# A change to a kernel

A Trainium2 kernel in raw Bass. Each change is traced through the code before it is run; then its result is given, and at the end why.

## The inputs

From the reference program:

~~~python
D_MODEL = 1024
BATCH = 1
SEQ = 256
DEPTH = 1
CHUNK = 64
CONV_A_GROUPS = 8
CONV_A_GROUP_DIM = D_MODEL // 16
CONV_A_DIM = CONV_A_GROUPS * CONV_A_GROUP_DIM
CONV_A_WIDTH = 3
DN_HEADS = 4
DN_HEAD_DIM = D_MODEL // 8
DN_DIM = DN_HEADS * DN_HEAD_DIM
DN_CONV_WIDTH = 4
MIX_DIM = CONV_A_DIM + DN_DIM
IN_PROJ_DIM = 3 * CONV_A_DIM + 4 * DN_DIM + 2 * DN_HEADS
N_GROUPS = 4
EXPERTS_PER_GROUP = 8
N_EXPERTS = N_GROUPS * EXPERTS_PER_GROUP
TOP_K = 2
EXPERT_FF = D_MODEL // 2
MOE_BLOCK = 128
EPS = 1e-6
DEPTH_2 = 2
N_EVEN = (DEPTH_2 + 1) // 2
N_ODD = DEPTH_2 // 2
RET_HEADS = 4
RET_DV = D_MODEL // 2 // RET_HEADS
RET_DK = RET_DV
ROPE_BASE = 10000.0
GLA_HEADS = 4
GLA_DV = D_MODEL // 2 // GLA_HEADS
GLA_DK = GLA_DV // 2
GLA_RANK = 16
GLA_TAU = 16.0
AB_IN = sum(AB_SIZES)
HGRN_DK = 128
HGRN_HEADS = D_MODEL // HGRN_DK
HGRN_DV = D_MODEL // HGRN_HEADS
C_IN = 4 * D_MODEL
D_FF = ((8 * D_MODEL // 3 + 255) // 256) * 256
N_EXPERTS_2 = 8
_drawn_inputs = setup_inputs
def setup_inputs(seed=0):
    out = dict(first_inputs(seed))
    for name, value in second_inputs(seed + 1).items():
        if name != "x":
            out[name + "_2"] = value
    return out
def setup_inputs(seed=0):
    import zlib
    import numpy as np
    out = dict(_drawn_inputs(seed))
    spreads = {}
    factors = {'norm_mix_g_2': 2.91,
     'norm_ffn_g_2': 9.13,
     'final_norm_g_2': 8.076,
     'gla_b_a2_2': 4.074,
     'ret_norm_g_2': 22.853,
     'gla_norm_g_2': 8.0,
     'hgrn_lb_logits_2': 8.0,
     'hgrn_norm_g_2': 30.417}
    for name, (base, spread) in spreads.items():
        noise = np.random.default_rng([zlib.crc32(name.encode()), seed]).standard_normal(out[name].shape)
        drawn = base * np.exp(spread * noise) if base else spread * noise
        out[name] = __import__('jax').numpy.asarray(drawn.astype(out[name].dtype))
    for name, factor in factors.items():
        out[name] = (out[name] * factor).astype(out[name].dtype)
    return out
~~~

## The kernel

This version passes the check below. Parts that the changes do not touch are left out, as marked.

~~~python
from contextlib import ExitStack
import concourse.bass as bass
from concourse import mybir
import numpy as np
F32 = mybir.dt.float32
F32R = mybir.dt.float32r
I32 = mybir.dt.int32
ALU = mybir.AluOpType
ACT = mybir.ActivationFunctionType
AX_X = mybir.AxisListType.X
EXP_LN = "natural_log_exp_and_others"
P = 128
T = 256
NT = T // P
D = 1024
# ... lines 16 to 19 left out
HC = H4 * T
# ... lines 21 to 30 left out
LEVELS = (32, 16, 8, 4, 2, 1)
# ... lines 32 to 35 left out
C_RET = C_LEVEL + len(LEVELS) * P
# ... lines 37 to 61 left out
def constants():
# ... lines 63 to 71 left out
    for n, s in enumerate(LEVELS):
# ... lines 73 to 96 left out
    def step(self):
        self.n += 1
        return self.sem, 1
    def name(self, what):
        assert (self.label, what) not in self.found, (self.label, what)
        self.found[self.label, what] = self.n
    def at(self, what):
        return self.sem, self.known[self.label, what] if self.known else 1
    def last(self, back=0):
        return self.sem, self.n - back
def program(nc, known, A):
    found = {}
    ctx = ExitStack()
    with ctx:
# ... lines 111 to 116 left out
        def two_views(name, shape, cuts):
            with ExitStack() as parts:
                rounded = [parts.enter_context(nc.sbuf_tensor(f"{name}_r{n}", [P, size], F32R))
                           for n, size in enumerate(cuts)]
# ... lines 121 to 125 left out
        small = sb("small", [P, SMALLS])
        ones = sb("ones", [P, P])
        zero1 = sb("zero1", [P, 4])
        ARENA = 20700
        ARENA_CUTS = [2400, 7984, 10240]
        arena, arena_r = two_views("arena", [P, ARENA], ARENA_CUTS)
        trips = sb("trips", [P, 2], I32)
        expert_of = sb("expert_of", [P, 8], I32)
        psum = ctx.enter_context(nc.psum_tensor("psum", [P, 8, 512], F32))
        eye = consts[:, C_EYE:C_EYE + P]
        group_ones = consts[:, C_GROUP:C_GROUP + P]
        causal = consts[:, C_CAUSAL:C_CAUSAL + P]
        before = consts[:, C_BEFORE:C_BEFORE + P]
        def level_mask(n):
            return consts[:, C_LEVEL + n * P:C_LEVEL + (n + 1) * P]
        def param(name, n=1, at=0):
            return small[:, SMALL[name] + at:SMALL[name] + at + n]
        def carve(at, n):
            assert at + n <= ARENA
            return arena[:, at:at + n]
        def carve_r(at, n):
            part = 0
            while at >= ARENA_CUTS[part]:
                at -= ARENA_CUTS[part]
                part += 1
            assert at + n <= ARENA_CUTS[part]
            return arena_r[part][:, at:at + n]
        def bank(b, n=1):
            return psum[:, b:b + n, :].rearrange("p b c -> p (b c)")
        def quarter(ap, r):
# ... lines 156 to 161 stand in the diff
            return mask.unsqueeze(1).to_broadcast([P, n, P])
        def blocks(ap):
            return ap.rearrange("p (n i) -> p n i", i=P)
        loaded_small = sem("loaded_small")
        loaded_consts = sem("loaded_consts")
        loaded_x = [sem(f"loaded_x_{r}") for r in range(4)]
        landed = {part: [sem(f"{part}_landed_{s}") for s in range(SLOTS)]
                  for part in ("one", "two")}
        gate_up_landed = [[sem(f"moe1_gate_up_landed_{s}_{half}") for half in range(2)] for s in range(4)]
        down_landed = [sem(f"moe1_down_landed_{x}") for x in range(2)]
        loaded_positions = sem("loaded_positions")
        out_written = sem("out_written")
        stages = ("mix1", "route1", "mix2", "ffn", "hgrn", "route2", "final")
        V = {s: steps(f"{s}_vector") for s in stages}
        S = {s: steps(f"{s}_scalar") for s in stages}
        E = {s: steps(f"{s}_tensor") for s in stages}
        G = {s: steps(f"{s}_pool") for s in stages}
        moe_sems = {}
        for m in ("moe1", "moe2"):
            moe_sems[m] = {w: sem(f"{m}_{w}") for w in (
                "gate_done", "up_done", "silu_done", "hidden_done", "hiddenT_done", "hiddenT_kept",
                "down_done", "y_kept", "shareT_done", "shareT_kept", "spread_done", "spread_added",
                "gathered", "gathered_kept", "pick_ready", "share_ready", "start")}
        moe2_used, y_more_kept = sem("moe2_used"), sem("moe2_y_more_kept")
        landed2 = [sem(f"moe2_landed_{s}") for s in range(SLOTS2)]
        def cols(w, c0, n=512):
            return w[:, c0:c0 + n].rearrange("(k p) n -> p k n", p=P), KC, n
        def rows(w, r0, k):
            return w[r0:r0 + k * P, :].rearrange("(k p) n -> p k n", p=P), k, D
        w_in, w_out = A["w_in"][0], A["w_out"][0]
# ... lines 192 to 207 left out
        for half in range(2):
# ... lines 209 to 222 left out
        def piece_used(name):
            stage = ("mix1" if name in order["one"] else "ffn" if name.startswith("ffn") else
                     "hgrn" if name[0] == "h" or name.startswith("out3") else "mix2")
            return E[stage].at(f"{name}_1")
# ... lines 227 to 245 left out
        def _(sp):
# ... lines 247 to 311 left out
            def moe2_load(e, at):
# ... lines 313 to 315 left out
                if what == "d":
                    quarter, half = n // 2, n % 2
                    size = Q // P * D // 2
                    r0 = c0 + quarter * Q
                    src = wd2[e, r0:r0 + Q, :].rearrange("e (p c) n -> p (e c n)", p=P)[:, half * size:(half + 1) * size]
                else:
                    size = 4 * Q
                    src = (wg2 if what == "g" else wu2)[e, n * P:(n + 1) * P, c0:c0 + size].rearrange("e p n -> p (e n)")
                sp.dma_start(chunk(at)[:, 0:size], src).then_inc(landed2[at % SLOTS2], 16)
# ... lines 325 to 383 left out
        def normed(dve, st, after=lambda r: None):
# ... lines 385 to 400 left out
        def tokens_hi(act, st):
            for r in range(4):
                act.wait_ge(*V[st].at(f"h{r}"))
                nc.scalar.activation(quarter(tok[0], r), quarter(hT, r), ACT.Copy).then_inc(*S[st].step())
# ... lines 405 to 409 left out
        def tokens_lo(dve, st):
            for r in range(4):
                dve.wait_ge(*S[st].at(f"tok_hi{r}"))
                nc.vector.tensor_tensor(quarter(tok[1], r), quarter(hT, r), quarter(tok[0], r).bitcast(F32),
                                        ALU.subtract).then_inc(*V[st].step())
# ... lines 415 to 430 left out
        def weights_hi_of(act, st, part, name, quarters, before=None):
# ... lines 432 to 434 left out
            for q in quarters:
# ... lines 436 to 438 left out
                nc.scalar.activation(w_hi[:, :, c], w[:, :, c], ACT.Copy).then_inc(*S[st].step())
                S[st].name(f"{name}_hi{q}")
        def weights_lo_of(eng, steps_of, st, part, name, quarters=range(4)):
            w = ring[:, slot_of(part, name), :].rearrange("p (k n) -> p k n", n=512)
            lo = ring_r[slot_of(part, name)][:, :].rearrange("p (k n) -> p k n", n=512)
            for q in quarters:
                eng.wait_ge(*S[st].at(f"{name}_hi{q}"))
                c = slice(q * P, (q + 1) * P)
                eng.tensor_tensor(lo[:, :, c], w[:, :, c], w_hi[:, :, c].bitcast(F32), ALU.subtract)\
                    .then_inc(*steps_of[st].step())
                steps_of[st].name(f"{name}_lo{q}")
        def lo_ready(st, name, q):
            return (V if name == "q" and q < 2 else G)[st].at(f"{name}_lo{q}")
        def project_first(pe, st, part, name, between=lambda: None):
            lo = ring_r[slot_of(part, name)][:, :].rearrange("p (k n) -> p k n", n=512)
            b0 = 2 * (proj_count[0] % 2)
            proj_count[0] += 1
            for half in range(2):
# ... lines 457 to 461 left out
                first_product(pe, st, lambda n: bank(b0 + half)[:, n * T:(n + 1) * T], (w_hi, lo),
# ... lines 463 to 466 left out
        def project(pe, st, part, name, free, quarters=range(4)):
            lo = ring_r[slot_of(part, name)][:, :].rearrange("p (k n) -> p k n", n=512)
            b0 = 2 * (proj_count[0] % 2)
            proj_count[0] += 3 in quarters
            for q in quarters:
# ... lines 472 to 475 left out
                pe.wait_ge(*G[st].at(f"{name}_lo{q}"))
                c = slice(q * P, (q + 1) * P)
                for k in range(KC):
                    mm = three(bank(b0 + half)[:, j * T:(j + 1) * T], (w_hi[:, k, c], lo[:, k, c]),
# ... lines 480 to 484 left out
            return b0
        def project_rows(pe, st, part, name, free, quarters=range(4)):
            lo = ring_r[slot_of(part, name)][:, :].rearrange("p (k n) -> p k n", n=512)
            b0 = 2 * (proj_count[0] % 2)
            proj_count[0] += 3 in quarters
            for half in sorted({q // 2 for q in quarters}):
                pe.wait_ge(*G[st].at(f"{name}_lo{2 * half + 1}"))
                c = slice(half * 256, (half + 1) * 256)
                for t in range(NT):
# ... lines 494 to 496 left out
                    ts = slice(t * P, (t + 1) * P)
                    for k in range(KC):
                        mm = three(bank(b0 + t)[:, c], (tok[0][:, k, ts], tok[1][:, k, ts]),
# ... lines 500 to 505 left out
            return b0
# ... lines 507 to 579 left out
        m1_X, m1_Y, m1_U = (carve(3120 + 3 * HC + 3072 + HC * n, HC) for n in range(3))
# ... lines 581 to 587 left out
        def mixer1_tensor(pe):
# ... lines 589 to 615 left out
            for h in range(H4):
                for t in range(NT):
                    mm = nc.tensor.matmul(inst(bank(4, 2), h, t), gv[:, h, t:t + 1].to_broadcast([P, P]), causal,
# ... lines 619 to 635 left out
            for h in range(H4):
                for t in range(NT):
                    mm = nc.tensor.matmul(inst(bank(4, 2), h, t), bv[:, h, t:t + 1].to_broadcast([P, P]), eye,
# ... lines 639 to 643 left out
            for h in range(H4):
                for t in range(NT):
                    mm = nc.tensor.matmul(inst(bank(6, 2), h, t), inst(m1_k, h, t), inst(m1_kb, h, t),
# ... lines 647 to 649 left out
            for h in range(H4):
                for t in range(NT):
                    mm = nc.tensor.matmul(inst(bank(4, 2), h, t), inst(m1_k, h, t), inst(m1_q, h, t),
                                          start=True, stop=True)
            mm.then_inc(*e.step())
            e.name("AT")
            proj("z", (0, 1))
            pe.wait_ge(*s.at("ya_sq"))
            for half in range(2):
                mm = nc.tensor.matmul(bank(2 + half), group_ones, m1_sq[0][:, half * 512:(half + 1) * 512],
                                      start=True, stop=True)
            mm.then_inc(*e.step())
            e.name("ya_sum")
            proj("z", (2, 3))
            pe.wait_ge(*s.at("z_1"))
            pe.wait_ge(*s.at("ya_ln"))
            for h in range(H4):
                for t in range(NT):
                    mm = nc.tensor.transpose(inst(bank(0, 2), h, t), inst(m1_k, h, t), eye)
            mm.then_inc(*e.step())
            e.name("krow")
            for h in range(H4):
                for t in range(NT):
                    mm = nc.tensor.transpose(inst(bank(2, 2), h, t), inst(m1_v, h, t), eye)
            mm.then_inc(*e.step())
            e.name("vrow")
            pe.wait_ge(*v.at("Y0"))
            pe.wait_ge(*v.at("AT"))
            for h in range(H4):
                for t in range(NT):
                    mm = nc.tensor.transpose(inst(bank(4, 2), h, t), inst(m1_Y, h, t), eye)
            mm.then_inc(*e.step())
            e.name("X0")
# ... lines 683 to 696 stand in the diff
                if n == 1:
                    pe.wait_ge(*v.at("kvrows"))
                    pe.wait_ge(*v.at("AT"))
                for half in range(2):
                    pe.wait_ge(*s.at(f"U{n}_{half}"))
# ... lines 702 to 711 stand in the diff
            for h in range(H4):
                for t in range(NT):
                    mm = nc.tensor.matmul(inst(bank(2, 2), h, t), inst(m1_Y, h, t), inst(m1_vb, h, t),
                                          start=True, stop=True)
            mm.then_inc(*e.step())
            e.name("u")
            for h in range(H4):
                for t in range(NT):
                    mm = nc.tensor.matmul(inst(bank(0, 2), h, t), inst(m1_kbg, h, t), inst(m1_Y, h, t),
                                          start=True, stop=True)
            mm.then_inc(*e.step())
            e.name("wT")
            pe.wait_ge(*s.at("wT"))
            pe.wait_ge(*v.at("u"))
            pe.wait_ge(*v.at("qd"))
            out = OutProjection(pe, st, "one", "out1", m1_ycat, range(4), [v.at("ya_out")])
            for c in range(NCH):
                t, off = c // 2, (c % 2) * CH
                if c:
                    pe.wait_ge(*v.at(f"S{c - 1}"))
                    for h in range(H4):
                        mm = nc.tensor.matmul(bank(4)[:, h * P:(h + 1) * P], inst(m1_wT, h, t),
                                              m1_S[(c - 1) % 2][:, h * P:(h + 1) * P], start=True, stop=True)
                    mm.then_inc(*e.step())
                    e.name(f"vp{c}")
                    out.fill(1)
                    pe.wait_ge(*v.at(f"vn{c}"))
                if c < NCH - 1:
                    kd = (m1_kd, m1_kd2)[c % 2]
                    for h in range(H4):
                        mm = nc.tensor.matmul(bank(5)[:, h * P:(h + 1) * P], inst(kd, h, t), inst(m1_u, h, t),
# ... lines 743 to 745 left out
                for h in range(H4):
# ... lines 747 to 750 left out
                    mm = nc.tensor.matmul(o, inst(m1_u, h, t), inst(m1_AT, h, t)[:, off:off + CH],
# ... lines 752 to 762 left out
        def mixer1_scalar(act):
# ... lines 764 to 784 left out
            def keep(name, out, func=ACT.Copy, rounded=0):
                b0 = 2 * (PROJ1.index(name) % 2)
                for half in range(2):
# ... lines 788 to 790 left out
                    nc.scalar.activation(out(half), bank(b0 + half).rearrange("p (b t) -> p b t", t=T),
# ... lines 792 to 814 left out
            act.wait_ge(*v.at("gdiff"))
            nc.scalar.activation(m1_g[:, 64:80], m1_g[:, 64:80], ACT.Exp).then_inc(*s.step())
            s.name("gexp")
            act.wait_ge(*v.at("DT_raw"))
            nc.scalar.activation(m1_DT, m1_DT, ACT.Exp).then_inc(*s.step())
            s.name("DT")
            keep("a_c", lambda half: two(m1_ac, half))
            for n, (w, out) in enumerate((("q", m1_AT), ("k", m1_vb))):
                act.wait_ge(*e.at(f"{w}_sum"))
                nc.scalar.activation(out, bank(4 + 2 * n, 2), ACT.Ln, bias=eps_col).then_inc(*s.step())
                act.wait_ge(*s.last())
                nc.scalar.activation(out, out, ACT.Exp, scale=-0.5).then_inc(*s.step())
                s.name(f"{w}_rstd")
            keep("a_b", lambda half: two(m1_ab, half))
            act.wait_ge(*v.at("ya"))
            nc.scalar.activation(m1_sq[0], m1_ycat[:, 0:HC], ACT.Square).then_inc(*s.step())
            s.name("ya_sq")
            act.wait_ge(*e.at("ya_sum"))
            nc.scalar.activation(m1_ac, bank(2, 2), ACT.Ln, bias=eps_col, scale=1.0 / CH).then_inc(*s.step())
            s.name("ya_ln")
            act.wait_ge(*s.last())
            nc.scalar.activation(m1_ac, m1_ac, ACT.Exp, scale=-0.5).then_inc(*s.step())
            s.name("ya_rstd")
            keep("z", lambda half: two(m1_sz, half), ACT.Silu)
            act.preload_act_table_set(EXP_LN)
            act.wait_ge(*e.at("X0"))
            nc.scalar.activation(m1_X, bank(4, 2), ACT.Copy).then_inc(*s.step())
            s.name("X0")
            for n in range(1, len(LEVELS)):
                for half in range(2):
# ... lines 845 to 852 stand in the diff
            s.name("wT")
            act.wait_ge(*e.at(f"o{NCH - 1}"))
            nc.scalar.activation(m1_sq[1], bank(6, 2), ACT.Square).then_inc(*s.step())
            s.name("o_sq")
            act.wait_ge(*e.at("o_sum"))
            nc.scalar.activation(m1_X, bank(4, 2), ACT.Ln, bias=eps_col, scale=1.0 / P).then_inc(*s.step())
            act.wait_ge(*s.last())
            nc.scalar.activation(m1_X, m1_X, ACT.Exp, scale=-0.5).then_inc(*s.step())
            s.name("o_rstd")
        def mixer1_pool(pool):
            st = "mix1"
            g, v = G[st], V[st]
            pool.wait_ge(*v.at("q_lo0"))
            weights_lo_of(nc.gpsimd, G, st, "one", "q", (2, 3))
            for name in PROJ1[1:-2]:
                weights_lo_of(nc.gpsimd, G, st, "one", name)
            pool.wait_ge(loaded_consts, 16)
            for n in range(1, len(LEVELS)):
                if n == 1:
                    pool.wait_ge(*v.at("Y0"))
                else:
                    if n > 2:
                        pool.wait_ge(*E[st].at(f"U{n - 2}_1"))
                m = level_mask(len(LEVELS) - 1 - n)
                nc.gpsimd.tensor_tensor(blocks(m1_mt[n % 2]), blocks(m1_LT), spread(m), ALU.mult)\
                    .then_inc(*g.step())
                g.name(f"MT{n}")
        def mixer1_vector(dve):
            st = "mix1"
            e, s, v = E[st], S[st], V[st]
            nc.vector.memset(ones[:, :], 1.0).then_inc(*v.step())
            nc.vector.memset(eps_col, EPS).then_inc(*v.step())
            v.name("ready")
            dve.wait_ge(loaded_small, 16)
            for r in range(4):
                with_gain(dve, st, param("mix_g", 8), r, (loaded_x[r], 16))
            normed(dve, st)
            tokens_lo(dve, st)
            weights_lo_of(nc.vector, V, st, "one", "q", range(2))
            dve.wait_ge(*v.last())
            dve.wait_ge(loaded_consts, 16)
            nc.vector.memset(m1_convin[:, :, 0:3], 0.0).then_inc(*v.step())
            nc.vector.memset(m1_ahx[:, :, 0:2], 0.0).then_inc(*v.step())
            v.name("pads")
            dve.wait_ge(*e.at("tail"))
            lg = bank(6)[:, 0:16].rearrange("p (t n) -> p n t", n=8)
            nc.vector.tensor_copy(ht(gcol["beta"]), lg[:, 0:4, :]).then_inc(*v.step())
            nc.vector.tensor_tensor(ht(gcol["t3"]), lg[:, 4:8, :],
                                    param("dt_bias", 4).unsqueeze(2).to_broadcast([P, H4, NT]), ALU.add)\
                .then_inc(*v.step())
            dve.wait_ge(*v.last())
            nc.vector.scalar_tensor_tensor(gcol["t1"], gcol["t3"], -1.0, gcol["t3"], ALU.mult, ALU.min)\
                .then_inc(*v.step())
            v.name("logits")
            dve.wait_ge(*s.at("gates"))
            nc.vector.tensor_scalar(gcol["t0"], gcol["t0"], 1e37, 1.0, ALU.min, ALU.add).then_inc(*v.step())
            nc.vector.scalar_tensor_tensor(gcol["t3"], gcol["t3"], 0.0, gcol["t2"], ALU.max, ALU.add)\
                .then_inc(*v.step())
            dve.wait_ge(*v.last())
            nc.vector.reciprocal(gcol["beta"], gcol["t0"]).then_inc(*v.step())
# ... lines 913 to 937 left out
            nc.vector.tensor_tensor(gcol["kdec0"], gcol["gl"], gcol["gc"], ALU.subtract).then_inc(*v.step())
# ... lines 939 to 941 left out
            for h in range(H4):
                for t in range(NT):
                    nc.vector.tensor_scalar(inst(m1_DT, h, t), inst(bank(4, 2), h, t), ht(gcol["gc"])[:, h, t:t + 1],
                                            0.0, ALU.subtract, ALU.min).then_inc(*v.step())
# ... lines 946 to 990 left out
            nc.vector.tensor_tensor(m1_q, m1_q, m1_expG, ALU.mult).then_inc(*v.step())
            v.name("qd")
            dve.wait_ge(*s.at("ya_rstd"))
            for b in range(4):
                nc.vector.scalar_tensor_tensor(y[:, b, :], y[:, b, :], param("conv_a_g", 1, b),
                                               m1_ac[:, b * T:(b + 1) * T], ALU.mult, ALU.mult).then_inc(*v.step())
            v.name("ya_out")
            dve.wait_ge(*v.last())
            nc.vector.tensor_tensor(blocks(m1_Y), blocks(m1_LT), spread(level_mask(len(LEVELS) - 1)), ALU.mult)\
                .then_inc(*v.step())
            dve.wait_ge(*v.last())
            nc.vector.scalar_tensor_tensor(blocks(m1_Y), blocks(m1_Y), -1.0, spread(eye), ALU.mult, ALU.add)\
                .then_inc(*v.step())
            v.name("Y0")
            def by_token(out, in_, col):
                nc.vector.tensor_tensor(blocks(out), blocks(in_), gcol[col].unsqueeze(2).to_broadcast([P, 8, P]),
                                        ALU.mult).then_inc(*v.step())
            dve.wait_ge(*v.last())
            dve.wait_ge(*e.at("krow"))
            by_token(m1_kbg, bank(0, 2), "bg")
            by_token(m1_kd, bank(0, 2), "kdec0")
            for h in range(H4):
                nc.vector.tensor_copy(m1_g[:, 100 + 4 * h:104 + 4 * h], m1_expG[:, h * T + CH - 1:(h + 1) * T:CH])\
                    .then_inc(*v.step())
            dve.wait_ge(*v.last())
            by_token(m1_kd2, bank(0, 2), "kdec1")
            dve.wait_ge(*e.at("vrow"))
            by_token(m1_vb, bank(2, 2), "beta")
            v.name("kvrows")
            for n in range(1, len(LEVELS)):
                last = n == len(LEVELS) - 1
# ... lines 1022 to 1031 stand in the diff
            v.name("u")
            dve.wait_ge(*v.last())
            for c in range(NCH):
                t, off = c // 2, (c % 2) * CH
                if c:
                    dve.wait_ge(*e.at(f"vp{c}"))
                    u = per_head(m1_u)[off:off + CH, :, t * P:(t + 1) * P]
                    nc.vector.tensor_tensor(u, u, bank(4)[off:off + CH, :].rearrange("p (h n) -> p h n", n=P),
                                            ALU.subtract).then_inc(*v.step())
                    v.name(f"vn{c}")
                if c < NCH - 1:
                    dve.wait_ge(*e.at(f"Sp{c}"))
                    if c > 1:
                        dve.wait_ge(*e.at(f"o{c - 1}"))
                    for h in range(H4):
                        hs = slice(h * P, (h + 1) * P)
                        if c == 0:
                            nc.vector.tensor_copy(m1_S[0][:, hs], bank(5)[:, hs]).then_inc(*v.step())
                        else:
                            nc.vector.scalar_tensor_tensor(m1_S[c % 2][:, hs], m1_S[(c - 1) % 2][:, hs],
                                                           m1_g[:, 100 + 4 * h + c:101 + 4 * h + c], bank(5)[:, hs],
                                                           ALU.mult, ALU.add).then_inc(*v.step())
                    v.name(f"S{c}")
                    dve.wait_ge(*v.last())
            dve.wait_ge(*s.at("o_rstd"))
            yb = m1_ycat[:, HC:2 * HC]
            nc.vector.scalar_tensor_tensor(yb, bank(6, 2), param("dn_g"), m1_X, ALU.mult, ALU.mult).then_inc(*v.step())
            dve.wait_ge(*v.last())
            nc.vector.tensor_tensor(yb, yb, m1_sz, ALU.mult).then_inc(*v.step())
            v.name("y")
            add_residual(dve, st, "out1", "route1", param("ffn_g", 8))
# ... lines 1063 to 1159 left out
        def route_scalar(act, m, waits):
# ... lines 1161 to 1171 left out
            for half in range(2):
                for t in range(NT):
# ... lines 1174 to 1176 left out
                    if m.groups:
                        nc.scalar.activation(row.rearrange("p (k b c) -> p k b c", k=KC, b=KC)[:, :, 4 * half:4 * half + 4, :],
                                             bank(4 + 2 * t + half).rearrange("p (b c k) -> p k b c", b=4, k=KC),
                                             ACT.Copy, scale=by_token_).then_inc(*s.step())
                    else:
                        nc.scalar.activation(row[:, half * 512:half * 512 + 512], bank(4 + 2 * t + half),
                                             ACT.Copy, scale=by_token_).then_inc(*s.step())
# ... lines 1184 to 1192 left out
        def route_vector(dve, m):
# ... lines 1194 to 1219 left out
            if g:
# ... lines 1221 to 1223 left out
                nc.vector.tensor_tensor(gd, lg[:, :, 0:g], top.unsqueeze(2).to_broadcast([P, NT, g]), ALU.subtract)\
# ... lines 1225 to 1244 left out
            nc.vector.tensor_tensor(w[:, 520:522], top2, top, ALU.subtract).then_inc(*v.step())
# ... lines 1246 to 1281 left out
            else:
# ... lines 1283 to 1301 left out
                for t in range(NT):
                    per_item(inner, g2[:, t, :])
                    do(nc.vector.tensor_tensor(m.by_pass(m.slot)[:, t], inner.unsqueeze(1).to_broadcast([P, m.passes, n]),
                                               base, ALU.subtract))
# ... lines 1306 to 1400 left out
        def moe_scalar(act, m):
# ... lines 1402 to 1409 left out
            def keep_share(i):
                act.wait_ge(sem_["shareT_done"], i + 2)
                act.wait_ge(sem_["spread_done"], i * 4 + 1)
                nc.scalar.activation(q_shareT, bank(4)[0:PC, 0:T], ACT.Copy).then_inc(sem_["shareT_kept"], 1)
            def keep_gathered(i):
                act.wait_ge(sem_["gathered"], i + 2)
                nc.scalar.activation(q_Xg, bank(7), ACT.Copy).then_inc(sem_["gathered_kept"], 1)
            def keep_hidden(i):
                act.wait_ge(sem_["hiddenT_done"], i + 2)
                act.wait_ge(sem_["down_done"], i + 1)
                nc.scalar.activation(q_hidT.rearrange("p (f c) -> p f c", f=4),
                                     bank(6).rearrange("p (f c) -> p f c", f=4)[:, :, 0:PC], ACT.Copy)\
# ... lines 1422 to 1427 left out
            with nc.Fori(0, n, engines=[act.engine], hint_back_edge=True) as i:
# ... lines 1429 to 1434 left out
                nc.scalar.activation(q_y[:, 0:512], bank(2)[0:PC, :], ACT.Copy)
                nc.scalar.activation(q_y[:, 512:1024], bank(2)[PC:2 * PC, :], ACT.Copy).then_inc(sem_["y_kept"], 1)
# ... lines 1437 to 1514 left out
        def moe2_tensor(pe):
# ... lines 1516 to 1528 left out
            def gate_or_up(i, what, b, ks):
                Q = BLOCKS2[b][1]
                b0 = 0 if what == "g" else 3
                for k in ks:
# ... lines 1533 to 1535 left out
                    for j in range(2):
                        for n in range(4):
                            h, a = n // 2, n % 2
                            x = k * C2 + a * MORE
                            mm = nc.tensor.matmul(bank(b0 + j)[n * MORE:(n + 1) * MORE, 0:Q], z_Xg[:, x:x + MORE],
                                                  w[:, (2 * h + j) * Q:(2 * h + j + 1) * Q],
                                                  start=(k == 0), stop=(k == KC - 1))
                    if is_large(i):
                        for q in range(4):
                            x = k * C2 + MAIN
                            mm = nc.tensor.matmul(bank(b0 + 2)[q * MORE:(q + 1) * MORE, 0:Q], z_Xg[:, x:x + MORE],
# ... lines 1547 to 1567 left out
            def hidden_transposed(i, b):
                Q = BLOCKS2[b][1]
                b0 = 3 if b == 0 else 0
                pe.wait_ge(sem_["hidden_done"], i * 2 + b + 2)
                for j in range(3 if is_large(i) else 2):
                    for c in range(Q // P):
                        mm = nc.tensor.transpose(bank(b0 + j)[:, c * P:(c + 1) * P],
                                                 z_hid[:, j * 512 + c * P:j * 512 + (c + 1) * P], eye)
                mm.then_inc(sem_["hiddenT_done"], 1)
            def down(i, b, quarters):
                Q = BLOCKS2[b][1]
                n_c = Q // P
                pe.wait_ge(sem_["hiddenT_kept"], i * 2 + b + 2)
                for q in quarters:
# ... lines 1582 to 1585 left out
                    for c in range(n_c):
                        first, last = b == 0 and q == 0 and c == 0, b == 1 and q == 3 and c == n_c - 1
                        def rows_of(half, n0, n):
                            flat = c * D + half * 512 + n0
                            size = n_c * D // 2
                            return chunk(at + flat // size)[:, flat % size:flat % size + n]
# ... lines 1592 to 1637 left out
        def moe2_scalar(act):
# ... lines 1639 to 1641 left out
            def silu(i, b):
                Q = BLOCKS2[b][1]
# ... lines 1644 to 1649 left out
            def keep_share(i):
                act.wait_ge(sem_["shareT_done"], i + 2)
                act.wait_ge(sem_["spread_done"], i * 4 + 1)
                nc.scalar.activation(x_shareT, bank(5)[:, 0:T], ACT.Copy).then_inc(sem_["shareT_kept"], 1)
            def keep_gathered(i):
                C = slots_of(i)
                for r in range(2):
# ... lines 1657 to 1659 left out
                    nc.scalar.activation(kept, out, ACT.Copy).then_inc(sem_["gathered_kept"], 1)
            def keep_hidden(i, b):
                Q = BLOCKS2[b][1]
                b0 = 3 if b == 0 else 0
                act.wait_ge(sem_["hiddenT_done"], i * 2 + b + 2)
                for j in range(3 if is_large(i) else 2):
                    ins = nc.scalar.activation(z_hidT[:, j * 512:j * 512 + Q], bank(b0 + j)[:, 0:Q], ACT.Copy)
                ins.then_inc(sem_["hiddenT_kept"], 1)
            def keep_y(i):
                act.wait_ge(moe2_used, (i + 1) * len(LOADS2))
                act.wait_ge(sem_["spread_done"], i * 4 + 5)
                for h in range(2):
                    ins = nc.scalar.activation(x_y[0:MAIN, h * 512:(h + 1) * 512], bank(6)[h * MAIN:(h + 1) * MAIN, :],
                                               ACT.Copy)
# ... lines 1674 to 1688 left out
        def moe2_vector(dve):
# ... lines 1690 to 1705 left out
            def hidden(i, b):
                Q = BLOCKS2[b][1]
# ... lines 1708 to 1749 left out
        c_w = [carve(0, HC), carve(HC, HC)]
        c_qt, c_kt, c_AT = (carve(HC * n, HC) for n in (2, 3, 4))
        c_kd = [carve(HC * 5, HC), carve(HC * 6, HC)]
        c_S = [carve(HC * 7, 512), carve(HC * 7 + 512, 512)]
        y_cat = carve(HC * 8, KC * T)
        c_small = carve(HC * 20, 128)
        c_decay = c_small[:, 0:16]
        c_retk = c_small[:, 16:24]
        c_lb, c_omlb, c_kscale = c_small[:, 24:32], c_small[:, 32:40], c_small[:, 64:72]
        NL = len(LEVELS)
        c_early, c_late = (hT[:, 4 * n:4 * n + 4, :].rearrange("p k t -> p (k t)") for n in range(2))
        BANK_USES = ["r0", "r1", "r2", "kr"] + [f"r{n}" for n in range(3, NL + 1)]
        class Gated:
            def __init__(self, st, tag, nb, q, k, g, v, gate, y, gain):
                self.st, self.tag, self.nb = st, tag, nb
                self.q, self.k, self.g, self.v, self.gate, self.y, self.gain = q, k, g, v, gate, y, gain
                self.N = nb * T
                self.w = [w[:, 0:self.N] for w in c_w]
                self.padded = nb == 2
                self.kl = c_early[:, 0:self.N]
                self.eg = c_early[:, 512:1024] if self.padded else c_late
                self.qd = c_late if g is not None else c_qt
            def head(self, ap, h):
                at = h % 2 * 2 + h // 2 if self.padded else h
                return ap[:, at * T:(at + 1) * T]
            def keys(self, ap, h):
                at = h // 2 if self.padded else h
                return ap[:, at * T:(at + 1) * T]
            def decayed(self, n):
                if self.padded:
# ... lines 1780 to 1797 stand in the diff
            return 4 + 2 * (BANK_USES.index(use) % 2)
        def wait_for_bank(pe, x, use):
            at = BANK_USES.index(use)
            if at >= 2:
                before_ = BANK_USES[at - 2]
                pe.wait_ge(*(S[x.st].at(x.tag + "kd") if before_ == "kr" else V[x.st].at(f"{x.tag}taken{before_[1:]}")))
        def gated_tensor_round(pe, x, n):
            v, tag = V[x.st], x.tag
            if n == 3:
                pe.wait_ge(*v.at(tag + "kl"))
                wait_for_bank(pe, x, "kr")
                k_rows(pe, x, x.kl, bank_of("kr"))
            if n == 0:
                pe.wait_ge(*v.at(tag + "ready"))
                k, q = x.k, c_qt if x.padded else x.q
            else:
# ... lines 1814 to 1820 stand in the diff
            act.wait_ge(*v.at(f"{x.tag}d{n}"))
            nc.scalar.activation(w, w, ACT.Exp).then_inc(*s.step())
            s.name(f"{x.tag}w{n}")
            if n == 1:
                act.wait_ge(*v.at(x.tag + "last"))
                nc.scalar.activation(x.kl, x.kl, ACT.Exp).then_inc(*s.step())
                s.name(x.tag + "el")
                nc.scalar.activation(x.eg, x.g, ACT.Exp).then_inc(*s.step())
                s.name(x.tag + "eg")
        def gated_scalar_rows(act, x):
            s = S[x.st]
            for b in range(x.N // 512):
                act.wait_ge(*E[x.st].at(f"{x.tag}kr{b}"))
                for half in range(2):
                    nc.scalar.activation(c_kd[half][:, b * 512:(b + 1) * 512], bank(bank_of("kr") + b), ACT.Copy,
                                         scale=consts[:, C_HALF + half:C_HALF + half + 1]).then_inc(*s.step())
            s.name(x.tag + "kd")
        def gated_difference(dve, x, n):
            v = V[x.st]
            size = LEVELS[n - 1]
            w = x.w[n % 2]
            edge = x.g.rearrange("p (b i) -> p b i", i=2 * size)[:, :, size - 1:size]\
                .to_broadcast([P, x.N // (2 * size), size])
            nc.vector.tensor_tensor(older(w, size), edge, older(x.g, size), ALU.subtract).then_inc(*v.step())
            nc.vector.tensor_tensor(newer(w, size), newer(x.g, size), edge, ALU.subtract).then_inc(*v.step())
            v.name(f"{x.tag}d{n}")
        def masked_queries(dve, x, w, out, half):
            for par in range(2):
                nc.vector.scalar_tensor_tensor(half(parity(out, par)), half(x.q),
                                               consts[:, C_HALF + par:C_HALF + par + 1], half(w),
                                               ALU.mult, ALU.mult).then_inc(*V[x.st].step())
        def gated_vector_round(dve, x, n):
# ... lines 1853 to 1858 left out
            if n == 0:
                chunks = x.g.rearrange("p (b i) -> p b i", i=CH)
                nc.vector.tensor_tensor(x.kl.rearrange("p (b i) -> p b i", i=CH),
                                        chunks[:, :, CH - 1:CH].to_broadcast([P, x.N // CH, CH]), chunks,
                                        ALU.subtract).then_inc(*v.step())
                v.name(tag + "last")
                return
            size = LEVELS[n - 1]
# ... lines 1867 to 1871 left out
            if x.padded:
                masked_queries(dve, x, w, q, lambda ap: newer(ap, size))
            else:
                nc.vector.tensor_tensor(newer(q, size), newer(x.q, size), newer(w, size), ALU.mult).then_inc(*v.step())
            nc.vector.tensor_tensor(older(k, size), older(x.k, size), older(w, size), ALU.mult).then_inc(*v.step())
# ... lines 1877 to 1893 left out
        def take_scores(dve, x, n):
            e, v = E[x.st], V[x.st]
            b0 = bank_of(f"r{n}")
            dve.wait_ge(*e.at(f"{x.tag}r{n}"))
            if n == 0:
                nc.vector.tensor_tensor(blocks(c_AT), blocks(bank(b0, 2)), spread(eye), ALU.mult).then_inc(*v.step())
            else:
                dve.wait_ge(*v.at(f"{x.tag}taken{n - 1}"))
                size = LEVELS[n - 1]
                mask = newer(level_mask(n - 1), size).bitcast(I32).unsqueeze(1)\
                    .to_broadcast([P, 8, P // (2 * size), size])
                at, new = (newer(ap, size).rearrange("p (n b) i -> p n b i", n=8) for ap in (c_AT, bank(b0, 2)))
                nc.vector.copy_predicated(at, mask, new).then_inc(*v.step())
            v.name(f"{x.tag}taken{n}")
        def k_rows(pe, x, k, b0=4):
            e = E[x.st]
            for b in range(x.N // 512):
                for j in range(4):
                    mm = nc.tensor.transpose(bank(b0 + b)[:, j * P:(j + 1) * P],
# ... lines 1913 to 1919 left out
        def attend_tensor(pe, x, out=None):
# ... lines 1921 to 1926 left out
            def add_to_state(c):
# ... lines 1928 to 1930 left out
                for h in range(H4):
                    kd = x.keys(c_kd[c % 2], h)[:, t * P:(t + 1) * P]
# ... lines 1933 to 1944 left out
            for c in range(NCH):
# ... lines 1946 to 1954 left out
                for h in range(H4):
                    o = bank(6 + t)[:, h * P + off:h * P + off + CH]
                    if c:
                        nc.tensor.matmul(o, c_S[(c - 1) % 2][:, h * P:(h + 1) * P],
                                         x.head(x.qd, h)[:, c * CH:(c + 1) * CH], start=True, stop=False)
                    mm = nc.tensor.matmul(o, value(h, t), inst(c_AT, h, t)[:, off:off + CH],
# ... lines 1961 to 2008 left out
        def keep_banks(act, st, name, names, base, out, func=ACT.Copy, scale=1.0, parts=range(2)):
            e, s = E[st], S[st]
            b0 = 2 * ((base + names.index(name)) % 2)
            for half in parts:
                round_next(act, st, "two", names, name, half)
                act.wait_ge(*e.at(f"{name}_{half}"))
                nc.scalar.activation(out(half), bank(b0 + half), func, scale=scale).then_inc(*s.step())
# ... lines 2016 to 2026 left out
        def mixer2_tensor(pe):
# ... lines 2028 to 2095 left out
            scores(pe, RET, "r0", a_k, a_q, 6)
# ... lines 2097 to 2103 left out
        def mixer2_scalar(act, waits):
# ... lines 2105 to 2144 left out
            for half, (name, out, scale) in enumerate((("bqk_0", b_q, 64 ** -0.5), ("bqk_1", b_k, 1.0))):
                round_next(act, st, "two", PROJ2, "bqk", half)
                act.wait_ge(*e.at(name))
                nc.scalar.activation(out, bank(2 * (B2 % 2) + half), ACT.Copy, scale=scale).then_inc(*s.step())
                s.name(name)
                if half == 0:
                    act.wait_ge(*e.at("low"))
                    nc.scalar.activation(b_low[0:16, :], bank(6)[0:16, 0:T], ACT.Copy).then_inc(*s.step())
# ... lines 2153 to 2176 left out
            for b in range(2):
                act.wait_ge(*e.at(f"akr{b}"))
                for half in range(2):
                    for h in (2 * b, 2 * b + 1):
                        nc.scalar.activation(c_kd[half][:, h * T:(h + 1) * T],
                                             bank(4 + b)[:, (h % 2) * T:(h % 2 + 1) * T], ACT.Copy,
# ... lines 2183 to 2188 left out
        def mixer2_pool(pool):
            for name in ("bqk", "bv", "aq", "ak", "bg", "av", "ag"):
                weights_lo_of(nc.gpsimd, G, "mix2", "two", name)
        def mixer2_vector(dve):
# ... lines 2193 to 2242 left out
            do(nc.vector.scalar_tensor_tensor(b_g, b_g, 0.0, c_qt[:, 0:512], ALU.min, ALU.subtract))
# ... lines 2244 to 2363 left out
        def ffn_scalar(act):
            st = "ffn"
            e, s, v = E[st], S[st], V[st]
            def split(n):
# ... lines 2368 to 2371 left out
                nc.scalar.activation(hi, src, ACT.Copy).then_inc(*s.step())
                s.name(f"w_hi{n}")
            def hidden_hi(c):
                act.wait_ge(*v.at(f"hid{c}"))
                if c >= 2:
                    act.wait_ge(*e.at(f"ffn_d{c - 2}_1"))
                nc.scalar.activation(f_hid_hi[c % 2], f_hid[c % 2], ACT.Copy).then_inc(*s.step())
# ... lines 2379 to 2396 left out
        def ffn_weights_lo(dve, n):
            src, lo, hi, _, _ = ffn_unit(n)
            dve.wait_ge(*S["ffn"].at(f"w_hi{n}"))
            nc.vector.tensor_tensor(lo, src, hi.bitcast(F32), ALU.subtract).then_inc(*V["ffn"].step())
            V["ffn"].name(f"w_lo{n}")
        def ffn_vector(dve):
# ... lines 2403 to 2406 left out
            def hidden_lo(c):
                dve.wait_ge(*s.at(f"hid_hi{c}"))
                if c >= 2:
                    dve.wait_ge(*e.at(f"ffn_d{c - 2}_1"))
                nc.vector.tensor_tensor(f_hid_lo[c % 2], f_hid[c % 2], f_hid_hi[c % 2].bitcast(F32), ALU.subtract)\
                    .then_inc(*v.step())
                v.name(f"hid_lo{c}")
            def after(what, c):
                if what == "u":
                    dve.wait_ge(*s.at(f"silu{c}"))
                    dve.wait_ge(*e.at(f"ffn_gu{c}_1"))
# ... lines 2418 to 2427 left out
            dve.wait_ge(*e.at(f"ffn_d{FFC - 1}_1"))
# ... lines 2429 to 2438 left out
        for half in range(2):
# ... lines 2440 to 2541 left out
        def hgrn_pool(pool):
            for name in ("hf0", "hq0", "hi0", "hg0", "hf1", "hq1", "hi1", "hg1"):
                weights_lo_of(nc.gpsimd, G, "hgrn", "two", name)
        def hgrn_vector(dve):
# ... lines 2546 to 2555 left out
            do(nc.vector.tensor_tensor(l0, lb[:, 0:8], m, ALU.subtract))
            do(nc.vector.tensor_tensor(l1, lb[:, 8:16], m, ALU.subtract))
# ... lines 2558 to 2566 left out
            do(nc.vector.tensor_tensor(c_lb, l1, l0, ALU.subtract))
# ... lines 2568 to 2658 left out
def laid_out(inputs):
# ... lines 2660 to 2665 left out
    def every(v):
        return np.broadcast_to(v.reshape(1, -1), (P, v.size))
# ... lines 2668 to 2703 left out
~~~

## The check

Each version is built for the chip and then run in the instruction-level simulator with its race detector on. The run must end, and the outputs must be finite and agree with the reference within bounds. A version can fail by a data race, a semaphore race, a deadlock, NaN or inf, wrong values, a read of memory that it has not written, or a refusal by the build. The simulator fills memory that was never written with NaN and refuses most reads of bytes that still belong to an earlier tile. The race detector takes semaphore waits and drains, with what follows from them, as order. Queue order serves between TensorE's matmuls and transposes, except in the row-tile case below; on another engine it does not order a compute instruction's write after an earlier compute instruction's read, whatever the distance. It also counts as data races, when nothing orders them, two engines on one PSUM bank and 32-partition quadrant, reads included; two matmuls from different row tiles of one tiling mode into one bank and quadrant; and two Pool instructions in which different Q7 cores both read or both write the same 16 partitions, the cores being counted from each operand's start partition. A wait on an engine's compute instruction covers its earlier compute instructions. Most reads of SBUF or PSUM bytes last written under another tensor's name are refused, padding included.

## Change 1, to the kernel above

~~~diff
--- before.py
+++ after.py
@@ -156,6 +156,10 @@
             return ap[:, 2 * r:2 * r + 2, :]
         def per_head(ap):
             return ap.rearrange("p (h t) -> p h t", h=H4)
+        def older(ap, size):
+            return ap.rearrange("p (b i) -> p b i", i=2 * size)[:, :, 0:size]
+        def newer(ap, size):
+            return ap.rearrange("p (b i) -> p b i", i=2 * size)[:, :, size:2 * size]
         def inst(ap, h, t):
             return ap[:, h * T + t * P:h * T + t * P + P]
         def spread(mask, n=8):
@@ -683,14 +687,15 @@
             pe.wait_ge(*s.at("X0"))
             for n in range(1, len(LEVELS)):
                 mt = m1_mt[n % 2]
+                size = LEVELS[len(LEVELS) - 1 - n]
                 pe.wait_ge(*G[st].at(f"MT{n}"))
                 if n > 1:
                     pe.wait_ge(*v.at(f"Y{n - 1}"))
                 for half in range(2):
                     for j in range(4):
                         c = half * 512 + j * P
-                        mm = nc.tensor.matmul(bank(4, 2)[:, c:c + P], mt[:, c:c + P], m1_X[:, c:c + P],
-                                              start=True, stop=True)
+                        mm = nc.tensor.matmul(older(bank(4, 2)[:, c:c + P], size), mt[:, c:c + P],
+                                              older(m1_X[:, c:c + P], size), start=True, stop=True)
                     mm.then_inc(*e.step())
                     e.name(f"U{n}_{half}")
                 last = n == len(LEVELS) - 1
@@ -702,10 +707,10 @@
                     for j in range(4):
                         c = half * 512 + j * P
                         if not last:
-                            nc.tensor.matmul(bank(6, 2)[:, c:c + P], m1_Y[:, c:c + P], m1_U[:, c:c + P],
-                                             start=True, stop=True)
-                        mm = nc.tensor.matmul(bank(0, 2)[:, c:c + P], m1_U[:, c:c + P], m1_Y[:, c:c + P],
-                                              start=True, stop=True)
+                            nc.tensor.matmul(older(bank(6, 2)[:, c:c + P], size), m1_Y[:, c:c + P],
+                                             older(m1_U[:, c:c + P], size), start=True, stop=True)
+                        mm = nc.tensor.matmul(newer(bank(0, 2)[:, c:c + P], size), m1_U[:, c:c + P],
+                                              newer(m1_Y[:, c:c + P], size), start=True, stop=True)
                     mm.then_inc(*e.step())
                     e.name(f"Z{n}_{half}")
             pe.wait_ge(*v.at(f"Y{len(LEVELS) - 1}"))
@@ -845,8 +850,9 @@
                     act.wait_ge(*e.at(f"U{n}_{half}"))
                     if n > 1:
                         act.wait_ge(*e.at(f"Z{n - 1}_{half}"))
-                    nc.scalar.activation(m1_U[:, half * 512:(half + 1) * 512], bank(4 + half), ACT.Copy)\
-                        .then_inc(*s.step())
+                    size = LEVELS[len(LEVELS) - 1 - n]
+                    nc.scalar.activation(older(m1_U[:, half * 512:(half + 1) * 512], size),
+                                         older(bank(4 + half), size), ACT.Copy).then_inc(*s.step())
                     s.name(f"U{n}_{half}")
             act.wait_ge(*e.at("wT"))
             nc.scalar.activation(m1_wT, bank(0, 2), ACT.Copy).then_inc(*s.step())
@@ -1022,10 +1028,12 @@
                 for half in range(2):
                     dve.wait_ge(*e.at(f"Z{n}_{half}"))
                     c = slice(half * 512, (half + 1) * 512)
+                    size = LEVELS[len(LEVELS) - 1 - n]
                     if not last:
-                        nc.vector.tensor_tensor(m1_X[:, c], m1_X[:, c], bank(6 + half), ALU.subtract)\
-                            .then_inc(*v.step())
-                    nc.vector.tensor_tensor(m1_Y[:, c], m1_Y[:, c], bank(half), ALU.subtract).then_inc(*v.step())
+                        x = older(m1_X[:, c], size)
+                        nc.vector.tensor_tensor(x, x, older(bank(6 + half), size), ALU.subtract).then_inc(*v.step())
+                    y = newer(m1_Y[:, c], size)
+                    nc.vector.tensor_tensor(y, y, newer(bank(half), size), ALU.subtract).then_inc(*v.step())
                 v.name(f"Y{n}")
             dve.wait_ge(*e.at("u"))
             nc.vector.tensor_copy(m1_u, bank(2, 2)).then_inc(*v.step())
@@ -1780,18 +1788,14 @@
                     return c_kt[:, n % 2 * 512:n % 2 * 512 + 512], c_qt
                 z = (c_kt, c_qt)[n % 2]
                 return z, z
-        def older(ap, size):
-            return ap.rearrange("p (b i) -> p b i", i=2 * size)[:, :, 0:size]
-        def newer(ap, size):
-            return ap.rearrange("p (b i) -> p b i", i=2 * size)[:, :, size:2 * size]
         def parity(ap, par):
             return ap[:, par * 512:(par + 1) * 512]
-        def scores(pe, x, name, k, q, b0):
+        def scores(pe, x, name, k, q, b0, part=lambda ap: ap):
             for h in range(H4):
                 for t in range(NT):
                     ts = slice(t * P, (t + 1) * P)
-                    mm = nc.tensor.matmul(inst(bank(b0, 2), h, t), x.keys(k, h)[:, ts], x.head(q, h)[:, ts],
-                                          start=True, stop=True)
+                    mm = nc.tensor.matmul(part(inst(bank(b0, 2), h, t)), x.keys(k, h)[:, ts],
+                                          part(x.head(q, h)[:, ts]), start=True, stop=True)
             mm.then_inc(*E[x.st].step())
             E[x.st].name(x.tag + name)
         def bank_of(use):
@@ -1814,7 +1818,8 @@
                 pe.wait_ge(*v.at(f"{tag}z{n}"))
                 k, q = x.decayed(n)
             wait_for_bank(pe, x, f"r{n}")
-            scores(pe, x, f"r{n}", k, q, bank_of(f"r{n}"))
+            scores(pe, x, f"r{n}", k, q, bank_of(f"r{n}"),
+                   (lambda ap: newer(ap, LEVELS[n - 1])) if n else lambda ap: ap)
         def gated_scalar_round(act, x, n):
             s, v = S[x.st], V[x.st]
             w = x.w[n % 2]
~~~

### Trace

1. The hunks, in order.
 - `older` and `newer` move up beside `per_head`, with bodies unchanged.
 - Tensor, U matmuls: `older` is applied to the output in banks 4-5 and to the moving operand `m1_X`.
 - Tensor, Z matmuls: `older` is applied to banks 6-7 and the moving `m1_U`; `newer` to banks 0-1 and the moving `m1_Y`. The stationary operands stay full width: `m1_Y[:, c:c + P]` and `m1_U[:, c:c + P]`.
 - Scalar: the copy to `m1_U` covers only `older` columns.
 - Vector: `m1_X` is updated on `older` columns, `m1_Y` on `newer` ones.
 - `scores` gains `part`; rounds with n > 0 write and stream only `newer` query columns.
 - No semaphore, wait or buffer is added or removed.

2. Names and shapes. `older` and `newer` are defined in `program` before mixer1, so every use finds them. With LEVELS = (32,16,8,4,2,1), `LEVELS[len(LEVELS) - 1 - n]` gives 2 for n=1, 8 for n=3 and 32 for n=5. For a 128-column slice the views are [P,32,2], [P,8,8] and [P,2,32], so 64 columns stream each time. Output and moving shapes agree. Each output stays inside one bank: c=384 with half=0 ends at column 511. For 512 columns the scalar and vector views are [P,128,2] to [P,8,32], alike on both sides. The partition dimension is untouched, and each vector subtract has one PSUM input.

3. Is restricting U's output to older columns right mathematically? `m1_Y` begins as `eye` minus the masked `m1_LT`, and `take_scores` uses `newer(level_mask(...))`, so a level mask selects older partitions by newer columns. Hence mt[p,a] is nonzero only for p older and a newer. U[a,b] = sum over p of mt[p,a] X[p,b]. X is block diagonal in blocks of `size`, so p older forces b older in the same pair. Newer columns of U are therefore exactly zero, and omitting them from PSUM loses no nonzero product.

4. Does the X update need more? Banks 6-7 get Y^T times U, whose moving operand is `older(m1_U...)`. Only columns written by the scalar copy are streamed, and the vector engine reads the same older columns. This product is sound.

5. Does the Y update need more? Banks 0-1 get `m1_U[:, c:c + P]` as stationary and `newer(m1_Y...)` as moving. By the Trainium skill's TensorE page a matmul computes lhsT.T @ rhs, so out[a,b] = sum over p of U[p,a] Y[p,b], with a running over all 128 stationary columns. Columns a that are newer must contribute zero, and those are the zeros of step 3. Which instruction stores those zeros into `m1_U`? The former copy did:
 `nc.scalar.activation(m1_U[:, half * 512:(half + 1) * 512], bank(4 + half), ACT.Copy)`.
 The new one writes `older(m1_U[...], size)` only, and no printed line clears the other columns. The question stays open and is followed by hand.

6. First trip, n=1, size 2. Columns 0,1 of every four are written; columns 2,3 keep whatever that part of the arena held. `m1_U` is `carve(3120 + 3 * HC + 3072 + HC * n, HC)` with n=2 and HC=1024, hence arena columns 11312 to 12335. Which earlier writers reach them depends on carves in left-out lines, so the content is either an earlier mixer temporary or unwritten memory. Either way the matmul loads it as weights for output partitions 2,3 of every four.

7. Does the vector read drop those rows? `y = newer(m1_Y[:, c], size)` takes all 128 partitions, and the subtract takes `newer(bank(half), size)` over all partitions too. So Y's rows in newer positions have sum U_stale[p,a] Y[p,b] subtracted. No mask follows.

8. Would a lucky zero initial content save it? At n=2, size 4, older columns are 0-3 of every eight and newer ones 4-7. Columns 4,5 were written at n=1 with U_1, whose nonzero rows include p=6,7. For a=4, out[4,6] contains U_1[6,4] Y[6,6], and Y[6,6] is 1. The subtraction removes U_1[6,4] from Y[4,6] when the right amount is zero. The wrong value therefore arises even from a zeroed buffer. At n=5, size 32, columns 32-63 hold leftovers of all earlier levels, so the damage accumulates.

9. Where does it go? `m1_Y` is stationary for later Z products, moving for "wT" and stationary for "u". Those feed `m1_wT`, `m1_u`, the state and the o product, then `yb` and the residual. The error is of the same order as entries of the inverse, far beyond rounding.

10. Ordering of the narrowed accesses. The tensor engine still waits `U{n}_{half}` before Z, scalar waits `Z{n - 1}_{half}` before rewriting `m1_U`, and vector waits `Z{n}_{half}`. The new accesses are subsets of the old, so these waits cover them.

11. The gated rounds. `scores` writes `newer` columns for all key partitions, with full stationary keys. `take_scores` reads `newer(bank(b0, 2), size)` under a mask for n > 0, with the same size `LEVELS[n - 1]`. Round 0 keeps full width and takes its diagonal through `eye`. Unwritten older PSUM columns are not read there. The lambda is called immediately, so n is the intended round. This part stands.

12. Weighing. The certain fault, on any schedule, is the full-width stationary `m1_U` with stale newer columns. Step 8 gives wrong finite numbers regardless of earlier content. If columns 11312 onward were never written, NaN or a refused read would come first at n=1; the deciding lines are left out, but fourteen-odd HC-sized temporaries sharing a 20700-column arena make an earlier finite occupant the likelier case. The forecast is wrong values.

Verdict before the run: it gives wrong values (chance of passing: 3 in 100).

### Result

The version produced NaN or inf.

~~~text
NonfiniteError: psum has 4513 nonfinite elements, 13.7725830078125%
~~~

## Trying a fix

Steps 5 to 8 found this fault: the full stationary `m1_U[:, c:c + P]` takes in columns that the copy under `older` leaves stale. The message's 4513 of 32768 elements (13.77%) fit a 128 by 256 view such as `newer(bank(half), size)`. Zeros must be supplied at every level, by matmul and copy alike.

~~~diff
--- before.py
+++ after.py
@@ -695,6 +695,6 @@
                     for j in range(4):
                         c = half * 512 + j * P
-                        mm = nc.tensor.matmul(older(bank(4, 2)[:, c:c + P], size), mt[:, c:c + P],
-                                              older(m1_X[:, c:c + P], size), start=True, stop=True)
+                        mm = nc.tensor.matmul(bank(4, 2)[:, c:c + P], mt[:, c:c + P], m1_X[:, c:c + P],
+                                              start=True, stop=True)
                     mm.then_inc(*e.step())
                     e.name(f"U{n}_{half}")
@@ -851,7 +851,6 @@
                     if n > 1:
                         act.wait_ge(*e.at(f"Z{n - 1}_{half}"))
-                    size = LEVELS[len(LEVELS) - 1 - n]
-                    nc.scalar.activation(older(m1_U[:, half * 512:(half + 1) * 512], size),
-                                         older(bank(4 + half), size), ACT.Copy).then_inc(*s.step())
+                    nc.scalar.activation(m1_U[:, half * 512:(half + 1) * 512], bank(4 + half), ACT.Copy)\
+                        .then_inc(*s.step())
                     s.name(f"U{n}_{half}")
             act.wait_ge(*e.at("wT"))
~~~

Each level again writes all of `m1_U`, with zeros in the newer columns, because `mt` pairs older partitions only with X's newer columns that are zero there. The Z products, the updates of `m1_X` and `m1_Y` and the gated scores stay narrow. Waits and counts are unchanged and no space is added. The remaining risk is a second fault in the gated rounds, whose reads under `newer` match their writes in the printed lines. Chance of passing: 92 in 100.

The patched version passed the check.

The pass confirms that stale `m1_U` columns were the fault and that the other narrowed accesses hold; the patched version was not run on a chip. The patch cures it and gives up the narrowed U matmul and copy. Neither hunk was tested alone.

"Zeros must be supplied at every level, by matmul and copy alike" is too strong: a memset of `newer(m1_U, size)`, ordered between the Z products, would supply them too.

## Why change 1 failed

The TensorE page's `lhsT.T @ rhs` decides it: every stationary column makes an output partition, so where the reader takes all partitions unmasked, as the subtract from `m1_Y` does, a column that is meant to add nothing has to hold zeros in every partition where the moving operand does not. Before the change the full-width matmul computed those zeros and the full-width scalar copy stored them afresh at each level. A chip would also multiply the leftovers and give wrong results; whether it overflows there is not run.

The trace in hindsight. Steps 5 to 8 found the cause. Step 12 went wrong in the ranking: "The forecast is wrong values." Step 8's example shows that a zeroed buffer still gives a wrong Y, but says nothing on finiteness, and step 12 took "wrong finite numbers regardless of earlier content" from it.

Step 9 assumed an error "of the same order as entries of the inverse" without following the feedback. The printed loop reuses the wrong Y as stationary for X, X makes the next U, and that U is again a stationary operand: five levels of products with no bound on the leftover bytes. That made NaN or inf at least as open as wrong finite values.

The "fourteen-odd HC-sized temporaries" rest on no printed count; the arena's 20700 columns do not show what occupied 11312 to 12335. Step 6's alternative, never-written bytes, fits the message badly: the check counts a read of memory that the version has not written as a failure of its own, and the message reports nonfinite elements instead. Finite leftovers that grew until they overflowed are likelier, but the message names no instruction.

To carry over. When a copy is narrowed to the nonzero columns of a block, check every use of that buffer that is wider than the new copy, a stationary operand above all, for the zeros the old copy stored. If the leftovers feed back through several products, do not assume that the error stays finite.
